# A change to a kernel

A Trainium2 kernel in raw Bass. Each change is traced through the code before it is run; then its result is given, and at the end why.

## The inputs

From the reference program:

~~~python
D_MODEL = 1024
BATCH = 1
SEQ = 1024
DEPTH = 2
CTX_LEN = 256
GRID_W = 64
ROPE_BASE = 10000.0
Q_BLOCK = 128
RMS_EPS = 1e-6
LN_EPS = 1e-5
A_WIDTH = 512
A_KERNEL = 31
B_HEADS = 4
B_HEAD_DIM = 64
B_V_DIM = 2 * B_HEAD_DIM
B_QK_COLS = B_HEADS * 2 * B_HEAD_DIM
B_WIDTH = B_HEADS * B_V_DIM
AB_IN = 2 * A_WIDTH + 2 * B_QK_COLS + B_WIDTH
AB_OUT = A_WIDTH + B_WIDTH
C_HEADS = 16
C_NOPE = 64
C_ROPE = 32
C_V = 64
C_Q_RANK = 768
C_KV_RANK = 256
C_IN = C_Q_RANK + C_KV_RANK + C_ROPE
FFN_HIDDEN = 2816
FFN_KERNEL = 3
N_EVEN = (DEPTH + 1) // 2
N_ODD = DEPTH // 2
kernel_name = 'hybrid_conv_diffattn_mla_dit_trunk'
_drawn_inputs = setup_inputs
def setup_inputs(seed: int = 0) -> dict:
    key = jax.random.key(seed)
    ks = iter(jax.random.split(key, 40))
    def nrm(shape, scale):
        return jax.random.normal(next(ks), shape, jnp.float32) * scale
    def gain(shape):
        return 1.0 + nrm(shape, 0.05)
    D = D_MODEL
    F = FFN_HIDDEN
    return {
        'x': nrm((BATCH, SEQ, D), 1.0),
        'c': nrm((BATCH, D), 1.0),
        'ctx': nrm((BATCH, CTX_LEN, D), 1.0),
        'c_ctx': nrm((D,), 1.0),
        'ada_w': nrm((DEPTH, D, 6 * D), 0.5 * D ** -0.5),
        'ada_b': nrm((DEPTH, 6 * D), 0.02),
        'norm_mix_pre': gain((DEPTH, D)),
        'norm_mix_post': gain((DEPTH, D)),
        'norm_ffn_pre': gain((DEPTH, D)),
        'norm_ffn_post': gain((DEPTH, D)),
        'ffn_w_up': nrm((DEPTH, D, 2 * F), D ** -0.5),
        'ffn_conv_w': nrm((DEPTH, FFN_KERNEL, F), FFN_KERNEL ** -0.5),
        'ffn_conv_b': nrm((DEPTH, F), 0.02),
        'ffn_w_down': nrm((DEPTH, F, D), F ** -0.5),
        'ab_w_in': nrm((N_EVEN, D, AB_IN), D ** -0.5),
        'a_conv_w': nrm((N_EVEN, A_KERNEL, A_WIDTH), A_KERNEL ** -0.5),
        'a_conv_b': nrm((N_EVEN, A_WIDTH), 0.02),
        'a_ln_g': gain((N_EVEN, A_WIDTH)),
        'a_ln_b': nrm((N_EVEN, A_WIDTH), 0.02),
        'b_lambda': nrm((N_EVEN, 4, B_HEAD_DIM), 0.1),
        'b_subln': gain((N_EVEN, B_V_DIM)),
        'ab_w_out': nrm((N_EVEN, AB_OUT, D), AB_OUT ** -0.5),
        'c_w_in': nrm((N_ODD, D, C_IN), D ** -0.5),
        'c_q_norm': gain((N_ODD, C_Q_RANK)),
        'c_kv_norm': gain((N_ODD, C_KV_RANK)),
        'c_w_uq': nrm((N_ODD, C_Q_RANK, C_HEADS * (C_NOPE + C_ROPE)), C_Q_RANK ** -0.5),
        'c_w_ukv': nrm((N_ODD, C_KV_RANK, C_HEADS * (C_NOPE + C_V)), C_KV_RANK ** -0.5),
        'c_w_out': nrm((N_ODD, C_HEADS * C_V, D), (C_HEADS * C_V) ** -0.5),
    }
def setup_inputs(seed=0):
    import zlib
    import numpy as np
    out = dict(_drawn_inputs(seed))
    spreads = {}
    factors = {'norm_mix_pre': 3.671,
     'norm_ffn_post': 2.856,
     'ffn_conv_b': 7.992,
     'a_conv_b': 7.653,
     'a_ln_g': 5.226,
     'a_ln_b': 8.0,
     'b_lambda': 7.274,
     'b_subln': 3.791,
     'c_q_norm': 8.0,
     'c_kv_norm': 3.805}
    for name, (base, spread) in spreads.items():
        noise = np.random.default_rng([zlib.crc32(name.encode()), seed]).standard_normal(out[name].shape)
        drawn = base * np.exp(spread * noise) if base else spread * noise
        out[name] = jnp.asarray(drawn.astype(out[name].dtype))
    for name, factor in factors.items():
        out[name] = (out[name] * factor).astype(out[name].dtype)
    return out
~~~

## The kernel

This version passes the check below. Parts that the changes do not touch are left out, as marked.

~~~python
import math
from collections import namedtuple
from contextlib import ExitStack, contextmanager
import numpy as np
import concourse.bass as bass
from concourse import mybir
F32 = mybir.dt.float32
F32R = mybir.dt.float32r
ALU = mybir.AluOpType
ACT = mybir.ActivationFunctionType
AX = mybir.AxisListType
P = 128
# ... lines 13 to 16 left out
SEQ = 1024
CTX = 256
T = SEQ + CTX
XT = SEQ // P
TT = T // P
# ... lines 22 to 27 left out
B_HEADS = 4
B_DIM = 64
LAMBDA_INIT = 0.8 - 0.6 * math.exp(-0.3 * 0)
C_HEADS = 16
C_NOPE = 64
# ... lines 33 to 38 left out
FT = FFN // P
# ... lines 40 to 43 left out
    def __init__(self, sem, ahead=0, step=1):
        self.sem, self.ahead, self.step = sem, ahead, step
# ... lines 46 to 48 left out
def stage(nc, name, signals, ahead=(), inherited=()):
    ahead = dict(ahead)
    handles = [nc.alloc_semaphore(name=f"{name}_{n}") for n in signals]
# ... lines 52 to 54 left out
    nc.clear_and_free_semaphores(handles + list(inherited))
# ... lines 56 to 75 left out
        self.first, self.groups, self.width, self.ks, self.ring = first, groups, width, ks, ring
# ... lines 77 to 94 left out
        src = self.ada_w[layer].rearrange("(k p) n -> p k n", p=P)
# ... lines 96 to 136 left out
class TokenTail:
# ... lines 138 to 188 left out
    def store_x(self, sp, turn, dst):
        s = self.s
        sp.wait_ge(s.x_new.sem, turn + 1)
        sp.dma_start(dst, self.x[:, turn % 3, :]).then_inc(self.x_stored[turn % 3].sem, 16)
# ... lines 193 to 291 left out
class FirstHead:
    LOADS = 6
    def __init__(self, nc, ctx):
        self.q, self.k_hi, self.k_lo = (ctx.enter_context(nc.sbuf_tensor(f"da_first_{n}", [P, 2, T], F32R))
                                        for n in ("q", "k_hi", "k_lo"))
# ... lines 297 to 302 stand in the diff
def load_heads(sp, qk, h, q, k_hi, k_lo, signal):
    rows = B_HEADS * 2 * B_DIM
# ... lines 305 to 311 left out
class FirstInputs:
    def __init__(self, nc, ctx, head):
        self.raw = ctx.enter_context(nc.sbuf_tensor("ab_raw", [P, 2, KD, P], F32))
        self.w_hi, self.w_lo = head.pieces(head.k_hi), head.pieces(head.k_lo)
# ... lines 316 to 333 left out
def first_norm(nc, inputs, silu, consts, squares, c, c_ctx, ada_w, ada_b, gain, x, ctx_rows, w_in):
# ... lines 335 to 338 left out
    with ExitStack() as ctx:
# ... lines 340 to 346 left out
        x_t = sb("x", [P, TT, D])
# ... lines 348 to 353 left out
        turned = ctx.enter_context(nc.psum_tensor("norm_turned", [P, 2, 2, BANK], F32))
# ... lines 355 to 484 left out
def project_conv_diff(nc, inputs, head, lam_vecs, h_hi, h_lo, conv_out, qk, v_rows, w_in, conv_w, conv_b, cos, sin, turn):
# ... lines 486 to 496 left out
    with ExitStack() as ctx:
# ... lines 498 to 515 left out
        qk_stored, v_stored = [s.qk0_stored, s.qk1_stored], [s.v0_stored, s.v1_stored]
# ... lines 517 to 527 left out
        def _(sp):
# ... lines 529 to 549 left out
            sp.dma_start(rows[:, 0:SEQ], src[:, 0:SEQ]).then_inc(head.conv_stored, 16)
            sp.dma_start(rows[:, SEQ:T], src[:, SEQ + HALO:T + HALO]).then_inc(head.conv_stored, 16)
        @block.scalar
        def _(act):
# ... lines 554 to 561 left out
            def hi(piece, dst):
                if piece >= 2:
                    act.wait_ge(raw_in[piece % 2].sem, 16 * (piece // 2))
                act.activation(dst, raw[:, piece % 2, :, :], ACT.Copy).then_inc(s.hi_done.sem, 1)
# ... lines 566 to 585 left out
            def first_step(i):
# ... lines 587 to 589 left out
                if i >= 2:
                    act.wait_ge(s.conv_stored.sem, 32 * (i - 1))
# ... lines 592 to 631 left out
            def values(t):
# ... lines 633 to 635 left out
                if t >= 2:
                    act.wait_ge(v_stored[t % 2].sem, 16 * (t // 2))
# ... lines 638 to 753 left out
        def _(pool):
            def store_conv(i):
                pool.wait_ge(s.conv_done.sem, i + 1)
                rows, src = conv_out[i * P:(i + 1) * P, :], conv[:, i % 2, :]
                pool.dma_start(rows[:, 0:SEQ], src[:, 0:SEQ]).then_inc(s.conv_stored.sem, 16)
                pool.dma_start(rows[:, SEQ:T], src[:, SEQ + HALO:T + HALO]).then_inc(s.conv_stored.sem, 16)
# ... lines 760 to 763 left out
                pool.wait_ge(s.qk_lo_done.sem, n + 1)
                pool.dma_start(qk[1][n * P:(n + 1) * P, :], qk_t[:, j, :]).then_inc(qk_stored[j].sem, 16)
# ... lines 766 to 772 stand in the diff
                if i >= 2:
                    store_conv(i - 2)
# ... lines 775 to 778 left out
            for t in range(2, TT):
                if t == 4:
                    store_conv(AT - 2)
                store_v(t)
# ... lines 783 to 789 stand in the diff
                i, part = divmod(piece, 4)
                j = piece % 2
# ... lines 792 to 803 left out
            def turned(i, j):
                n = i * 2 + j
                pe.wait_ge(s.copied.sem, n + 1)
                if n:
                    pe.wait_ge(s.sin_part.sem, n)
                for c in range(2):
                    mm = pe.matmul(turn_ps[:, c, :], turn[:, :], qk_t[:, j, c * BANK:(c + 1) * BANK],
                                   start=True, stop=True)
                mm.then_inc(s.turned.sem, 1)
# ... lines 813 to 849 left out
def bare_stage(nc, name, signals):
    handles = {n: nc.alloc_semaphore(name=f"{name}_{n}") for n in signals}
# ... lines 852 to 875 left out
class FirstLatents:
# ... lines 877 to 880 left out
    def __init__(self, nc, ctx, y_sum, gates, post, pre, x_old, x_new):
# ... lines 882 to 891 left out
        self.handles = [nc.alloc_semaphore(name=f"lat_{n}") for n in self.SIGNALS]
# ... lines 893 to 964 left out
class FirstWeights:
# ... lines 966 to 970 left out
        src = self.w_up.rearrange("(k p) (two f) -> p k two f", p=P, two=2)[:, :, self.GATE, 0:P]
        sp.dma_start(raw.rearrange("p (k n) -> p k n", n=P), src).then_inc(signal, 16)
    def split(self, dve, raw, loaded, rounded, done):
        dve.wait_ge(loaded, 16)
# ... lines 975 to 1156 left out
        self.groups, self.tiles = groups, sum(groups)
# ... lines 1158 to 1269 left out
def ffn_halved(nc, name, tokens, begun, plain, order, operands, prepared, lines, temps, sums, s_rows, acts, y_sum, banks,
# ... lines 1271 to 1273 left out
    N = 2 * PAIRS
    PL, PV = plain, plain // 2
    LAST = 7 * (N - PL)
# ... lines 1277 to 1298 left out
    items = [(g, f) for g in range(len(groups)) for f in range(FT)]
    def begins(g):
        return sum(groups[:g])
    with ExitStack() as ctx:
# ... lines 1303 to 1436 left out
        def _(act):
# ... lines 1438 to 1522 left out
            def split_down(j):
# ... lines 1524 to 1526 left out
                for i in range(2):
                    r = LAST + 2 + 2 * j + i
                    if j < 2:
                        act.wait_ge(s.step, r - 3 if r - 4 != LAST else r - 4)
# ... lines 1531 to 1551 left out
        def _(dve):
# ... lines 1553 to 1564 left out
            def join(n, f, t, a, b, done):
# ... lines 1566 to 1573 left out
                for i, (at_acc, m, col) in enumerate(pieces(t)):
                    dst = gate[f][:, col:col + m] if n % 2 == 0 else temps[f][:, at_acc:at_acc + m]
# ... lines 1576 to 1810 left out
        self.turned, self.product = [], []
# ... lines 1812 to 1822 left out
def diff_attention(nc, head, joined, o_heads, qk, v_rows, ident, silu, mod, ada_w, ada_b, ada_first):
    KT = T // P
    UNITS = [(u, 0) for u in range(XT)] + [(u, XT) for u in range(XT, TT)]
    NU = len(UNITS)
    ALL = B_HEADS * NU
# ... lines 1828 to 1833 left out
    def groups(n):
        first = unit(n)[1]
        return [list(range(a, min(a + 4, KT))) for a in range(first, KT, 4)]
# ... lines 1837 to 1841 left out
    def pair_at(n):
        p = (n - QP - 1) // QP
        return p if n % QP == 1 and 0 <= p < ALL // QP else None
    turn_fills, product_fill, ada_fill, released = [], [], [], []
    for n in range(ALL + QP):
        if n < ALL:
# ... lines 1848 to 1857 left out
    copies_before = [sum(map(len, turn_fills[:n + 1])) for n in range(ALL)]
    with ExitStack() as ctx:
        def sb(label, shape, dt=F32):
            return ctx.enter_context(nc.sbuf_tensor(f"da_{label}", shape, dt))
        q_st = [head.q, sb("q_stacked", [P, 2, T], F32R)]
        k_hi = [head.k_hi, sb("k_hi", [P, 2, T], F32R)]
        k_lo = [head.k_lo, sb("k_lo", [P, 2, T], F32R)]
# ... lines 1865 to 1869 left out
        lam_t = head.lam
# ... lines 1871 to 1874 left out
        t_ps = ctx.enter_context(nc.psum_tensor("da_turned", [P, 2, BANK], F32))
        s = ctx.enter_context(stage(nc, "da", [
# ... lines 1877 to 1883 stand in the diff
                       lambda g: t_ps[:, ada_fill[g] % 2, 0:D // 4], joined.mod_rows)
        block = ctx.enter_context(nc.Block())
        NEG_MAX, SUMS, INVERSE, FACTOR = 0, 2, 4, 6
        @block.sync
        def _(sp):
# ... lines 1889 to 1893 left out
            def values(h):
                if h >= 2:
                    sp.wait_ge(s.o_full.sem, (h - 1) * PAIRS)
# ... lines 1897 to 1902 stand in the diff
            m.load(sp, 1)
# ... lines 1904 to 1926 left out
        def _(act):
# ... lines 1928 to 1951 left out
            for n in range(ALL):
                if n + 1 < ALL:
# ... lines 1954 to 1956 left out
        def _(dve):
# ... lines 1958 to 1974 left out
            def combine(n):
                first, st = unit(n)[1] * P, stats[:, n % 4, :]
                a, b = e1[:, n % 3, first:T], e2[:, n % 2, first:T]
                dve.wait_ge(s.exp1.sem, n + 1)
                dve.wait_ge(s.exp2.sem, n + 1)
                dve.reciprocal(st[:, INVERSE:INVERSE + 2], st[:, SUMS:SUMS + 2]).then_inc(s.inverse.sem, 1)
                dve.wait_ge(s.inverse.sem, n + 1)
                dve.scalar_tensor_tensor(out=st[:, FACTOR:FACTOR + 1], in0=st[:, INVERSE + 1:INVERSE + 2],
                                         scalar=lam_small[:, 5:6], in1=st[:, SUMS:SUMS + 1], op0=ALU.mult,
                                         op1=ALU.mult).then_inc(s.factor.sem, 1)
                dve.wait_ge(s.factor.sem, n + 1)
                dve.scalar_tensor_tensor(out=a, in0=b, scalar=st[:, FACTOR:FACTOR + 1], in1=a, op0=ALU.mult,
                                         op1=ALU.add).then_inc(s.p_done.sem, 1)
            def output(pair):
# ... lines 1989 to 1991 left out
                dve.tensor_tensor(o_t[:, pair % 2, :], t_ps[:, product_fill[pair] % 2, 0:QP * P], pt[:, pair % 2, KT, :], ALU.mult)\
# ... lines 1993 to 2002 stand in the diff
                    m.add(dve, window(n - 1))
# ... lines 2004 to 2016 left out
        def _(pe):
            def scores(n, half):
# ... lines 2019 to 2021 left out
                if n == 0 and half == 0:
                    pe.wait_ge(head.loaded, 16 * head.LOADS)
                elif n % NU == 0 and half == 0:
                    pe.wait_ge(qk_in[j].sem, 16 * head.LOADS * (n // NU // 2 + j))
# ... lines 2026 to 2039 left out
            def turned(n, at):
                f, group = turn_fills[n][at], groups(n)[at]
                if at == 0:
                    pe.wait_ge(s.p_done.sem, n + 1)
                free(f)
                for g, kt in enumerate(group):
                    mm = pe.transpose(t_ps[:, f % 2, g * P:(g + 1) * P], e1[:, n % 3, kt * P:(kt + 1) * P],
                                      ident[:, :])
                if group[-1] == KT - 1:
                    g = len(group)
                    mm = pe.transpose(t_ps[:, f % 2, g * P:(g + 1) * P],
                                      stats[:, n % 4, INVERSE:INVERSE + 1].broadcast_to([P, P]), ident[:, :])
                mm.then_inc(s.t_full.sem, 1)
# ... lines 2053 to 2063 left out
                scores(0, half)
            for half in range(2):
# ... lines 2066 to 2075 stand in the diff
                    free(ada_fill[window(n)])
                    m.product(pe, window(n))
class JoinInputs:
    SIGNALS = ["uo0_in", "uo1_in", "small_in", "cols_in", "gates_in", "w0_in", "w1_in", "w2_in", "w3_in", "w4_in", "w5_in",
               "w6_in", "w7_in", "tail_stored", "last_row_stored"]
    def __init__(self, nc, ctx, conv_out, o_heads, ln_g, ln_b, subln, w_out, gate_rows, scale_rows, shift_rows, pre_gain,
# ... lines 2082 to 2095 left out
        self.handles = [nc.alloc_semaphore(name=f"out0_{n}") for n in self.SIGNALS]
# ... lines 2097 to 2100 left out
    def store_tails(self, sp):
        pairs, s = TT // QP, self.signals
        for at in (pairs - 2, pairs - 1):
# ... lines 2104 to 2110 left out
        for src, a in ((self.conv_out, 0), (self.o_heads, AT)):
# ... lines 2112 to 2142 left out
def join_project(nc, joined, y_hi, y_lo, post_gain, x_old, x_new, ident, first, more_hi, more_lo, even_ps, sums_ps, first_acc,
                 first_tokens):
    AT = A_WIDTH // P
    N = TT
# ... lines 2147 to 2153 left out
    with ExitStack() as ctx:
# ... lines 2155 to 2177 left out
        uo_in, w_in, loaded = joined.uo_in, joined.w_in, joined.signals
# ... lines 2179 to 2186 left out
        def _(sp):
# ... lines 2188 to 2206 left out
            sp.wait_ge(loaded.tail_stored.sem, 32)
# ... lines 2208 to 2210 left out
            for t in range(1, N + 1):
                inputs(t + 2)
                if t == N - 1:
                    sp.wait_ge(x_stored[(N - 3) % 3].sem, 16 * ((N - 3) // 3 + 1))
                    sp.wait_ge(s.h_done.sem, N - 2)
                    first.load(sp, first_raw, s.first_in.sem)
# ... lines 2217 to 2220 left out
            sp.wait_ge(loaded.last_row_stored.sem, 32)
# ... lines 2222 to 2317 left out
        def _(act):
# ... lines 2319 to 2378 left out
            act.wait_ge(loaded.small_in.sem, 48)
# ... lines 2380 to 2403 left out
        def _(dve):
# ... lines 2405 to 2439 left out
            def prepare():
                dve.wait_ge(loaded.cols_in.sem, 80)
# ... lines 2442 to 2446 left out
                dve.wait_ge(loaded.gates_in.sem, 32)
# ... lines 2448 to 2485 left out
            dve.wait_ge(loaded.small_in.sem, 48)
# ... lines 2487 to 2503 left out
            for t in range(N + 3):
                normalise(t + 1)
                centre(t + LEAD)
                if t == N:
                    dve.wait_ge(s.y_full.sem, N)
                    first.split(dve, first_raw, s.first_in.sem, s.first_hi.sem, s.first_lo.sem)
# ... lines 2510 to 2547 left out
def project_out(nc, name, y_hi, y_lo, tokens, weights, post, pre, x_old, x_new, ident, begun, late, third):
    N = tokens // P
# ... lines 2550 to 2552 left out
    with ExitStack() as ctx:
# ... lines 2554 to 2558 left out
        turned = ctx.enter_context(nc.psum_tensor(f"{name}_turned", [P, 2, BANK], F32))
        h_rows = ctx.enter_context(nc.sbuf_tensor(f"{name}_h_rows", [P, 2, KD, P], F32))
        tail = TokenTail(nc, ctx, name, s, post, pre, 2 if tokens > SEQ else 1, N, ident, None, turned, True)
        first_in = [s.first0_in, s.first1_in, s.first2_in]
# ... lines 2563 to 2573 left out
        def _(sp):
# ... lines 2575 to 2578 left out
            for t in range(N):
                if t == N - 1:
                    sp.wait_ge(s.w_used.sem, 1)
                    for h in range(begun.loads):
                        begun.load_up(sp, h, first_in[h].sem)
# ... lines 2584 to 2639 left out
        def _(act):
# ... lines 2641 to 2657 left out
            def first_split(b):
                f, kh = divmod(b, 2)
                act.wait_ge(first_in[kh].sem, 16)
# ... lines 2661 to 2768 left out
    N = TT
# ... lines 2770 to 2783 left out
    def groups(t):
        return ((0, 0, 4), (1, 4, LT), (2, LT, LT + 1)) if t < XT else ((1, QT, LT), (2, LT, LT + 1))
# ... lines 2786 to 2805 left out
        turned = ctx.enter_context(nc.psum_tensor("lat_turned", [P, 2, BANK], F32))
# ... lines 2807 to 3040 left out
def load_head(sp, h, q, k, q_parts, k_parts, signal):
    for dst, src in ((k[0], k_parts[0]), (q[0], q_parts[0]), (q[1], q_parts[1]), (k[1], k_parts[1])):
        sp.dma_start(dst[0:C_NOPE, :].bitcast(F32), src[h * C_NOPE:(h + 1) * C_NOPE, :]).then_inc(signal, 16)
    first = C_HEADS * C_NOPE + h * C_ROPE
    for dst, src in zip(q, q_parts):
        sp.dma_start(dst[C_NOPE:C_NOPE + C_ROPE, :].bitcast(F32), src[first:first + C_ROPE, :]).then_inc(signal, 16)
def load_positions(sp, k, k_parts, signal):
    for dst, src in zip(k, k_parts):
        sp.dma_start(dst[C_NOPE:C_NOPE + C_ROPE, :].bitcast(F32),
                     src[C_HEADS * C_NOPE:C_HEADS * C_NOPE + C_ROPE, :]).then_inc(signal, 16)
def project_heads(nc, q_parts, k_parts, v_rows, cq, ckv_t, k_pe, k_tail, w_first, first_w_in, w_uq, w_ukv, cos, sin, turn, q_first, k_first, first_in,
                  last_stored):
    CK, KK = C_Q_RANK // P, C_KV_RANK // P
    HD = C_NOPE + C_ROPE
    SCALE = HD ** -0.5
    k_chunks, q_chunks = token_chunks(T), token_chunks(SEQ)
    GROUP = 4
    GROUPS = C_HEADS // GROUP
    KV_W, Q_W = GROUP * 2 * C_V, GROUP * HD
    KP = len(k_chunks)
    KH, QT = C_HEADS // 2, 3 * GROUPS
    WSLOTS = 3
    items = [("k", 0), ("kpe", 0)] + [("k", j) for j in range(1, KH)] + [("v", t) for t in range(TT)]
# ... lines 3064 to 3070 stand in the diff
    def rests_before(n):
        return sum(has_rest[m] for m in range(n % 2, n, 2))
    at_pe = [n for n, (kind, _) in enumerate(items) if kind == "pe"]
    with ExitStack() as ctx:
# ... lines 3075 to 3078 left out
        wkv_hi, wkv_lo = (sb(f"wkv_{n}", [P, KK, 2, C_HEADS * C_V], F32R) for n in ("hi", "lo"))
# ... lines 3080 to 3090 left out
        s = ctx.enter_context(stage(nc, "up", [
            "x0_in", "x1_in", "w0_in", "w1_in", "tables_in", "pe_in", "x_hi", "x_split", "w_hi", "w_split", "full",
            "pe_step", "pe_sum", "q_copied", "q_turned", "q_step", "q_sum", "tile_hi", "tile_split",
            "hi_done", "lo_done", "hi0_stored", "hi1_stored", "lo0_stored", "lo1_stored"], inherited=(first_w_in,)))
# ... lines 3095 to 3108 left out
        def q_raw(m):
            g, r = divmod(m, 3)
            heads = w_raw[:, g % 2, :].rearrange("p (k h c) -> p k h c", k=CK, c=HD)
            if r == 0:
                return heads[:, :, :, C_NOPE:HD]
            return heads[:, :, 2 * (r - 1):2 * r, 0:C_NOPE]
        def q_half(w, m):
            return w[:, m % WSLOTS, :, :].rearrange("p k (h c) -> p k h c", c=C_ROPE if m % 3 == 0 else C_NOPE)
# ... lines 3117 to 3119 left out
        def _(sp):
# ... lines 3121 to 3151 left out
            for item in (("k", 0), ("kpe", 0), ("pe", 0), ("nope", 0)):
                n = items.index(item)
                sp.wait_ge(hi_stored[n % 2].sem, 16 * (n // 2 + 1))
                sp.wait_ge(lo_stored[n % 2].sem, 16 * (rests_before(n) + 1))
# ... lines 3156 to 3162 stand in the diff
        @block.tensor
        def _(pe):
            def turned(g):
                pe.wait_ge(s.q_copied.sem, g + 1)
                if g:
                    pe.wait_ge(s.q_step.sem, 2 * g)
                for a, n in q_chunks:
                    mm = pe.matmul(turn_ps[:, a:a + n], turn[:, :], q_t[:, g % 2, a:a + n], start=True, stop=True)
                mm.then_inc(s.q_turned.sem, 1)
            def bank_read(n):
                kind, j = items[n]
                if kind == "kpe":
                    pe.wait_ge(s.pe_step.sem, 1)
                elif kind == "v":
                    pe.wait_ge(s.hi_done.sem, n + 1)
                elif kind == "pe":
                    pe.wait_ge(s.q_copied.sem, j + 1)
                else:
                    pe.wait_ge(s.lo_done.sem, rests(n))
            for n, (kind, j) in enumerate(items):
# ... lines 3183 to 3194 left out
                elif kind == "kpe":
# ... lines 3196 to 3199 left out
                elif kind == "v":
                    pe.wait_ge(s.w_split.sem, GROUPS)
                    rows = slice(j * P, (j + 1) * P)
                    for a, width in token_chunks(C_HEADS * C_V):
# ... lines 3204 to 3220 left out
        def _(act):
# ... lines 3222 to 3233 left out
            def q_weights(m):
                g = m // 3
                act.wait_ge(w_in[g % 2].sem, 16 * ((GROUPS + g + 1) // 2))
                act.activation(q_half(wq_hi, m), q_raw(m), ACT.Copy).then_inc(s.tile_hi.sem, 1)
            def room(n):
                if n >= 2:
                    act.wait_ge(hi_stored[n % 2].sem, 16 * (n // 2))
                    if has_rest[n - 2]:
                        act.wait_ge(s.lo_done.sem, rests(n - 2))
            def rounded(n, src, width, rows=P, scale=1.0):
# ... lines 3244 to 3250 left out
            for n, (kind, j) in enumerate(items):
# ... lines 3252 to 3261 left out
                elif kind == "v":
                    room(n)
                    act.activation(out_hi[:, n % 2, 0:C_HEADS * C_V].bitcast(F32), src[:, 0:C_HEADS * C_V], ACT.Copy)\
# ... lines 3265 to 3267 left out
                    elif j < CK + WSLOTS:
                        q_weights(j - CK)
                else:
                    m = tile_of(kind, j)
                    if kind == "pe":
                        if j >= 2:
                            act.wait_ge(s.lo_done.sem, rests(at_pe[j - 2]))
# ... lines 3275 to 3284 left out
        def _(dve):
# ... lines 3286 to 3295 left out
            def q_weights(m):
# ... lines 3297 to 3299 left out
                if m % 3 == 2:
                    dve.wait_ge(s.tile_split.sem, m + 1)
                    dve.sem_inc(s.w_split.sem, 1)
            def room(n):
                if rests_before(n):
                    dve.wait_ge(lo_stored[n % 2].sem, 16 * rests_before(n))
                dve.wait_ge(s.hi_done.sem, n + 1)
            latents(0)
            kv_weights(0)
# ... lines 3309 to 3311 left out
            for n, (kind, j) in enumerate(items):
# ... lines 3313 to 3315 left out
                if kind == "k":
                    room(n)
                    dve.tensor_tensor(out[:, 0:T], src[:, 0:T], hi[:, 0:T], ALU.subtract)\
                       .then_inc(s.lo_done.sem, 1)
                    if j < 2:
                        kv_weights(2 + j)
                elif kind == "kpe":
# ... lines 3323 to 3333 left out
                    dve.tensor_tensor(out[0:C_ROPE, 0:T], pe_t[:, :], hi[0:C_ROPE, 0:T], ALU.subtract)\
                       .then_inc(s.lo_done.sem, 1)
                elif kind == "v":
                    if j < CK:
                        latents(KP + j)
                    elif j < CK + WSLOTS:
                        q_weights(j - CK)
                else:
                    m = tile_of(kind, j)
                    if m % 3 == 1:
# ... lines 3344 to 3352 left out
                        dve.tensor_tensor(out_lo[:, (n - 1) % 2, 0:SEQ], turned,
                                          out_hi[:, (n - 1) % 2, 0:SEQ].bitcast(F32), ALU.subtract)\
                           .then_inc(s.lo_done.sem, 1)
                    if kind == "nope":
                        room(n)
                        dve.scalar_tensor_tensor(out=out[:, 0:SEQ], in0=src[:, 0:SEQ], scalar=SCALE,
                                                 in1=hi[:, 0:SEQ], op0=ALU.mult, op1=ALU.subtract)\
                           .then_inc(s.lo_done.sem, 1)
# ... lines 3361 to 3363 left out
        def _(pool):
            for n, (kind, j) in enumerate(items[:N - LAST]):
                hi, lo = (x[:, n % 2, :].bitcast(F32) for x in (out_hi, out_lo))
                pool.wait_ge(s.hi_done.sem, n + 1)
                if kind == "v":
                    pool.dma_start(v_rows[j * P:(j + 1) * P, :], hi[:, 0:C_HEADS * C_V])\
                        .then_inc(hi_stored[n % 2].sem, 16)
                    continue
                if kind in ("k", "kpe"):
                    dst, width = k_parts, T
                    first, rows = (j * P, P) if kind == "k" else (C_HEADS * C_NOPE, C_ROPE)
                else:
                    dst, width, rows = q_parts, SEQ, P
                    first = j * P if kind == "nope" else C_HEADS * C_NOPE + j * P
                pool.dma_start(dst[0][first:first + rows, :], hi[0:rows, 0:width]).then_inc(hi_stored[n % 2].sem, 16)
                pool.wait_ge(s.lo_done.sem, rests(n))
                pool.dma_start(dst[1][first:first + rows, :], lo[0:rows, 0:width]).then_inc(lo_stored[n % 2].sem, 16)
            for m in range(2):
                pool.wait_ge(hi_stored[m].sem, 16 * len(range(m, N - LAST, 2)))
                pool.wait_ge(lo_stored[m].sem, 16 * sum(has_rest[m:N - LAST:2]))
def latent_attention(nc, y_hi, y_lo, q_parts, k_parts, v_rows, ident, w_raw, w_out, v_home, rows_home, q_first, k_first, first_in,
                     last_stored):
    HD = C_NOPE + C_ROPE
    KT = TT
    UNITS = C_HEADS * XT
    PAIRS = UNITS // 2
    PER_HEAD = XT // 2
    chunks = token_chunks(T)
    groups = (range(0, 4), range(4, 8), range(8, KT))
# ... lines 3393 to 3407 left out
    with ExitStack() as ctx:
        def sb(label, shape, dt=F32):
            return ctx.enter_context(nc.sbuf_tensor(f"mla_{label}", shape, dt))
        qs = q_first, [sb(f"q_{n}", [HD, SEQ], F32R) for n in ("hi", "lo")]
        ks = k_first, [sb(f"k_{n}", [HD, T], F32R) for n in ("hi", "lo")]
# ... lines 3413 to 3420 left out
        inv = sb("inv", [P, UNITS])
        s_ps = ctx.enter_context(nc.psum_tensor("mla_scores", [P, 2, 3 * BANK], F32))
        t_ps = ctx.enter_context(nc.psum_tensor("mla_turned", [P, 2, BANK], F32))
        s = ctx.enter_context(stage(nc, "mla", [
            "pe_in", "qk0_in", "qk1_in", "v0_in", "v1_in", "w_in", "s_full", "max", "exp", "inverted", "inv_spread", "t_full",
            "copied_vector", "copied_scalar", "o_done", "y_rounded", "y_done"], inherited=[first_in, last_stored]))
        qk_in, v_in = (s.qk0_in, s.qk1_in), (s.v0_in, s.v1_in)
        QK_LOADS = 6
        block = ctx.enter_context(nc.Block())
        @block.sync
        def _(sp):
            def head(h):
# ... lines 3433 to 3435 left out
            def values(h):
                if h >= 2:
                    sp.wait_ge(s.o_done.sem, (h - 1) * PER_HEAD)
# ... lines 3439 to 3445 stand in the diff
            values(1)
            for h in range(2, C_HEADS):
                head(h)
# ... lines 3449 to 3454 left out
        def _(pe):
            def scores(n, c):
# ... lines 3457 to 3459 left out
                if c == 0:
                    if n == 0:
                        pe.wait_ge(first_in, 16 * FIRST_LOADS)
                    elif t == 0:
# ... lines 3464 to 3475 left out
            def bank_free(f):
# ... lines 3477 to 3481 left out
                if at == PRODUCT:
                    pe.wait_ge(s.o_done.sem, pair)
# ... lines 3484 to 3486 left out
                if (unit, group) in by_vector:
                    pe.wait_ge(s.copied_vector.sem, vector)
                else:
                    pe.wait_ge(s.copied_scalar.sem, scalar)
            def turned(n, g):
                f = fill(n, g)
                if g == 0:
                    pe.wait_ge(s.exp.sem, n + 1)
                bank_free(f)
                for m, kt in enumerate(groups[g]):
                    mm = pe.transpose(t_ps[:, f % 2, m * P:(m + 1) * P], e[:, n % E_SLOTS, kt * P:(kt + 1) * P],
                                      ident[:, :])
                if n % 2 and g == 2:
                    pe.wait_ge(s.inv_spread.sem, n // 2 + 1)
                    mm = pe.transpose(t_ps[:, f % 2, 2 * P:3 * P], inv_rows[:, n // 2 % 2, :], ident[:, :])
                mm.then_inc(s.t_full.sem, 1)
            def product(pair):
# ... lines 3504 to 3507 left out
                pe.wait_ge(s.copied_vector.sem, vector)
                pe.wait_ge(s.copied_scalar.sem, scalar)
# ... lines 3510 to 3540 left out
        def _(act):
# ... lines 3542 to 3549 left out
            def turn_copy(n, g):
# ... lines 3551 to 3558 left out
                ins.then_inc(s.copied_scalar.sem, 1)
# ... lines 3560 to 3569 left out
        def _(dve):
# ... lines 3571 to 3576 left out
            def turn_copy(n, g):
# ... lines 3578 to 3581 left out
                dve.tensor_copy(pt[:, n // 2 % 2, n % 2, group[0]:group[-1] + 1, :],
                                t_ps[:, f % 2, 0:len(group) * P].rearrange("p (k n) -> p k n", n=P))\
                   .then_inc(s.copied_vector.sem, 1)
# ... lines 3585 to 3587 left out
            def output(p):
                f = product_fill(p)
                dve.wait_ge(s.t_full.sem, fills(f))
                if p >= 2:
                    dve.wait_ge(s.y_done.sem, p - 1)
# ... lines 3593 to 3597 left out
                ins.then_inc(s.o_done.sem, 1)
# ... lines 3599 to 3611 left out
        def _(pool):
# ... lines 3613 to 3620 left out
            for p in range(PAIRS):
                if p + 1 < PAIRS:
                    if p:
                        pool.wait_ge(s.y_done.sem, p)
# ... lines 3625 to 3630 left out
                pool.wait_ge(s.o_done.sem, p + 1)
                pool.tensor_copy(hi, src).then_inc(s.y_rounded.sem, 1)
                pool.wait_ge(s.y_rounded.sem, p + 1)
                pool.tensor_tensor(lo, src, hi.bitcast(F32), ALU.subtract).then_inc(s.y_done.sem, 1)
# ... lines 3635 to 3638 left out
def trunk(nc, i, consts, ropes, out):
# ... lines 3640 to 3646 left out
        first = (layer * 6 + part) * D
# ... lines 3648 to 3650 left out
    with ExitStack() as ctx:
        def sb(label, shape, dt=F32):
            return ctx.enter_context(nc.sbuf_tensor(label, shape, dt))
        ident, turn_a, turn_c = (sb(n, [P, P]) for n in ("ident", "turn_a", "turn_c"))
        silu = sb("silu", [P, KD, BLOCK])
        heads = ExitStack()
        head = FirstHead(nc, heads)
# ... lines 3658 to 3677 left out
        with ExitStack() as layer0:
# ... lines 3679 to 3695 left out
            first_w_in = nc.alloc_semaphore(name="first_w_in")
# ... lines 3697 to 3743 left out
        q_parts = [scratch(f"mla_q_{part}", C_HEADS * (C_NOPE + C_ROPE), SEQ) for part in ("hi", "lo")]
        k_parts = [scratch(f"mla_k_{part}", C_HEADS * C_NOPE + C_ROPE, T) for part in ("hi", "lo")]
        mla_v = scratch("mla_v", T, C_HEADS * C_V)
        with ExitStack() as layer1:
            first_head = ExitStack()
            q_first, k_first = ([first_head.enter_context(nc.sbuf_tensor(f"{name}_first_{part}", [C_NOPE + C_ROPE, n],
                                                                     F32R, side="right")) for part in ("hi", "lo")]
                                for name, n in (("q", SEQ), ("k", T)))
            first_in, last_stored = (nc.alloc_semaphore(name=n) for n in ("first_in", "last_stored"))
            project_heads(nc, q_parts, k_parts, mla_v, cq, ckv_t, k_pe, k_tail, w_first,
                          first_w_in, i.c_w_uq[0], i.c_w_ukv[0], ropes[2], ropes[3],
                          turn_c, q_first, k_first, first_in, last_stored)
            y_hi = layer1.enter_context(nc.sbuf_tensor("y_hi1", [P, KD, SEQ], F32R))
            y_lo = layer1.enter_context(nc.sbuf_tensor("y_lo1", [P, KD, SEQ], F32R))
            w_raw = layer1.enter_context(nc.sbuf_tensor("out1_raw", [P, KD, D], F32))
            latent_attention(nc, y_hi, y_lo, q_parts, k_parts, mla_v, ident, w_raw, i.c_w_out[0], ckv_t, w_first, q_first,
                             k_first, first_in, last_stored)
            first_head.close()
            kept.close()
            ring_hi, ring_lo = (layer1.enter_context(nc.sbuf_tensor(f"ring1_{n}", [P, 2, D], F32R)) for n in ("hi", "lo"))
            with nc.sbuf_tensor("upper1_hi", [P, 2, D], F32R) as upper_hi, nc.sbuf_tensor("upper1_lo", [P, 2, D], F32R) as upper_lo:
# ... lines 3765 to 3838 left out
~~~

## The check

Each version is built for the chip and then run in the instruction-level simulator with its race detector on. The run must end, and the outputs must be finite and agree with the reference within bounds. A version can fail by a data race, a semaphore race, a deadlock, NaN or inf, wrong values, a read of memory that it has not written, or a refusal by the build. The simulator fills memory that was never written with NaN and refuses most reads of bytes that still belong to an earlier tile.

## Change 1, to the kernel above

~~~diff
--- before.py
+++ after.py
@@ -297,6 +297,7 @@
         self.lam = ctx.enter_context(nc.sbuf_tensor("da_lam", [P, 4, B_DIM], F32))
         self.loaded = nc.alloc_semaphore(name="first_head_in")
         self.conv_stored = nc.alloc_semaphore(name="last_conv_stored")
+        self.v_stored = nc.alloc_semaphore(name="last_v_stored")
     def pieces(self, tensor):
         return tensor[:, :, :].rearrange("p a t -> p (a t)")[:, 0:2 * KD * P]\
             .rearrange("p (j k n) -> p j k n", j=2, n=P)
@@ -766,7 +767,7 @@
             def store_v(t):
                 pool.wait_ge(s.v_copied.sem, t + 1)
                 pool.dma_start(v_rows[t * P:(t + 1) * P, :], v_t[:, (t % 2) * BANK:(t % 2 + 1) * BANK])\
-                    .then_inc(v_stored[t % 2].sem, 16)
+                    .then_inc(head.v_stored if t == TT - 1 else v_stored[t % 2].sem, 16)
             for i in range(AT):
                 if i:
                     store_qk(i - 1, 1)
@@ -783,7 +784,7 @@
             pool.wait_ge(s.conv_stored.sem, 32 * (AT - 1))
             for j in range(2):
                 pool.wait_ge(qk_stored[j].sem, 32 * AT)
-                pool.wait_ge(v_stored[j].sem, 16 * TT // 2)
+                pool.wait_ge(v_stored[j].sem, 16 * len(range(j, TT - 1, 2)))
         @block.tensor
         def _(pe):
             def product(piece, between=None):
@@ -1877,7 +1878,7 @@
             "qk0_in", "qk1_in", "v0_in", "v1_in", "lam_step", "lam_exp", "lam_done",
             "s1_full", "s2_full", "max1", "max2", "exp1", "exp2", "inverse", "factor", "p_done",
             "t_full", "t_copied", "o_full", "o_out", "o0_stored", "o1_stored"] + Modulation.SIGNALS,
-            inherited=(head.loaded, head.conv_stored)))
+            inherited=(head.loaded, head.conv_stored, head.v_stored)))
         qk_in, v_in = [s.qk0_in, s.qk1_in], [s.v0_in, s.v1_in]
         o_stored = [s.o0_stored, s.o1_stored]
         m = Modulation(nc, ctx, "da", s, silu, mod, ada_w, ada_b, ada_first, ADA_GROUPS, D // 4, KD, 1,
@@ -1897,6 +1898,7 @@
                 sp.dma_start(v[:, h % 2, :, :], v_rows.rearrange("(t p) n -> p t n", p=P)[:, :, h * P:(h + 1) * P])\
                   .then_inc(v_in[h % 2].sem, 16)
             sp.wait_ge(head.conv_stored, 32)
+            sp.wait_ge(head.v_stored, 16)
             values(0)
             m.load(sp, 0)
             next_head(1)
@@ -1993,10 +1995,10 @@
                    .then_inc(s.o_out.sem, 1)
             maxima(0)
             for n in range(ALL + QP + 1):
+                if n < ALL:
+                    combine(n)
                 if n + 1 < ALL:
                     maxima(n + 1)
-                if n < ALL:
-                    combine(n)
                 if n and pair_at(n - 1) is not None:
                     output(pair_at(n - 1))
                 if n and window(n - 1) is not None:
@@ -2066,10 +2068,10 @@
                 scores(1, half)
             for n in range(ALL + QP):
                 for at in range(3):
+                    if n < ALL and at < len(groups(n)):
+                        turned(n, at)
                     if n + 2 < ALL and at < 2:
                         scores(n + 2, at)
-                    if n < ALL and at < len(groups(n)):
-                        turned(n, at)
                 if pair_at(n) is not None:
                     product(pair_at(n))
                 if window(n) is not None:
@@ -3064,7 +3066,7 @@
     for g in range(GROUPS):
         items += [("pe", g), ("nope", 2 * g), ("nope", 2 * g + 1)]
     N = len(items)
-    LAST = 2
+    LAST = 3
     has_rest = [kind != "v" for kind, _ in items]
     def rests(n):
         return sum(has_rest[:n + 1])
@@ -3156,7 +3158,7 @@
             load_positions(sp, k_first, k_parts, first_in)
             load_head(sp, 0, q_first, k_first, q_parts, k_parts, first_in)
             for n in range(N - LAST, N):
-                first = items[n][1] * P
+                first = items[n][1] * P + (C_HEADS * C_NOPE if items[n][0] == "pe" else 0)
                 for dst, src, done, value in ((q_parts[0], out_hi, s.hi_done, n + 1), (q_parts[1], out_lo, s.lo_done, rests(n))):
                     sp.wait_ge(done.sem, value)
                     sp.dma_start(dst[first:first + P, :], src[:, n % 2, 0:SEQ].bitcast(F32)).then_inc(last_stored, 16)
@@ -3439,7 +3441,7 @@
                 sp.dma_start(v[:, h % 2, :, :],
                              v_rows.rearrange("(t p) n -> p t n", p=P)[:, :, h * C_V:(h + 1) * C_V])\
                   .then_inc(v_in[h % 2].sem, 16)
-            sp.wait_ge(last_stored, 64)
+            sp.wait_ge(last_stored, 96)
             values(0)
             load_positions(sp, ks[1], k_parts, s.pe_in.sem)
             head(1)
~~~

### Trace

1. The hunks in order.
 - `FirstHead`: new semaphore `head.v_stored`.
 - `store_v`: the store of t = TT-1 signals `head.v_stored` instead of `v_stored[1]`.
 - End of the pool block: the wait on `v_stored[j]` becomes `16 * len(range(j, TT - 1, 2))`.
 - `diff_attention` stage: `head.v_stored` joins `inherited`.
 - sp in `diff_attention`: `sp.wait_ge(head.v_stored, 16)` before `values(0)`.
 - dve: `combine(n)` moves ahead of `maxima(n + 1)`.
 - pe: `turned(n, at)` moves ahead of `scores(n + 2, at)`.
 - `project_heads`: `LAST` goes from 2 to 3, which touches the pool loop, the sp loop, `out_hi`, `out_lo`, `hi_stored`, `lo_stored`, `last_stored`.
 - sp tail loop: row offset for a "pe" item.
 - `latent_attention`: the `last_stored` wait goes from 64 to 96.

2. Counts of `v_stored`. T = 1280 and TT = 10. Slot 1 is stored for t = 1, 3, 5, 7, 9; t = 9 now signals elsewhere, so `v_stored[1]` ends at 64. ACT's `values(t)` waits `16 * (t // 2)`: for t = 9 that is 64, given by t = 1, 3, 5, 7. For t = 8 slot 0 needs 64 from 0, 2, 4, 6. At the end, j = 0 waits 16 * 5 = 80 (t = 0 to 8) and j = 1 waits 16 * 4 = 64. All can be met. The conditional expression inside `then_inc` picks one handle, and `head.v_stored` is a raw handle, as `head.conv_stored` is.

3. Does anything read v_rows before the last store lands? `values(0)` reads all ten row tiles of v_rows after `sp.wait_ge(head.v_stored, 16)`. The store adds 16, and the Trainium skill's DMA page says that only the full 16 means that the data has landed. The DRAM side is closed by that line.

4. Does the SBUF side hold? sp's writes of v and head 1 come after the wait. The exponentials of unit 0 into e1 and e2 have no printed wait on `head.v_stored`: their scores wait on `head.loaded`. Whether e1, e2 or another early buffer lies over v_t depends on allocations which are left out. This stays an unproved risk.

5. dve order in `diff_attention`. Trip n = 0: `maxima(0)` runs before the loop, then `combine(0)` waits `exp1` and `exp2` at 1. These need only the maxima of unit 0, so no wait turns back on `maxima(1)`. A middle trip n: exp(n) needs maxima(n), issued in trip n-1 after `combine(n - 1)`. `combine(n)` then finishes and `maxima(n + 1)` follows. Could stats or e2 be overwritten? The slots are n % 4 and n % 2; `maxima(n + 1)` still comes after `combine(n - 1)`, so the former ordering survives. At n = ALL - 1 `combine` runs and `maxima` is skipped, and the output calls follow as before.

6. pe order. `scores(n + 2, 0)` now comes after `turned(n, 0)`, which waits `p_done` at n + 1. That needs exp(n), hence scores(n), issued at trip n - 2 or in the prologue. `maxima(n + 1)` needs scores(n + 1), issued in trip n - 1, so it is already ahead of `turned(n, 0)`. ACT's body at lines 1928-1956 is left out; since the older order put `scores(n + 2, 0)` ahead of `turned(n, 0)`, the new order makes the transposes wait for less. The order of the fills among `turned`, `product` and the modulation is unchanged, so the `free(f)` numbers still agree. For context units `groups(n)` has one group, and the `at < len(groups(n))` guard keeps it so. No cycle appears in the printed lines.

7. Items of `project_heads`. GROUPS = 4 and KH = 8. Index 0 is k0, 1 is kpe, 2 to 8 are k1 to k7, 9 to 18 are v0 to v9. From 19 on each group takes three: pe at 19, 22, 25, 28. So N = 31, and the last three are 28 = ("pe", 3), 29 = ("nope", 6), 30 = ("nope", 7). With LAST = 3 the pool loop `items[:N - LAST]` covers 0 to 27, and sp stores 28, 29 and 30.

8. Rows of the new sp store. Pool writes a pe item at `C_HEADS * C_NOPE + j * P`. The sp expression gives 3 * 128 + 1024 for item 28, the same place. Six stores of 16 make 96, which the new wait in `latent_attention` names. These agree.

9. Slots. Stores use `out_hi[:, n % 2]` and `out_lo[:, n % 2]`. Formerly the two sp items were 29 and 30, one per slot, with nothing after either in its slot. Now 28 and 30 share slot 0. What tells the writers of item 30 that the store of 28 is done? The dve branch for "nope" calls `room(n)`, whose line is `dve.wait_ge(lo_stored[n % 2].sem, 16 * rests_before(n))`.

10. Numbers for n = 30. `rests_before(30)` sums `has_rest` over even m below 30: 0, 2, 4, 6, 8, then no v item, then 20, 22, 24, 26, 28. That is 10, so the wait is for 160. Increments of `lo_stored[0]` come from pool only, for even items with a rest below 28: 0, 2, 4, 6, 8, 20, 22, 24, 26, which is 9, giving 144. Item 28's low store signals `last_stored` on sp. The wait can never be met.

11. Could another line supply the missing 16? The `stage` call for "up" passes only `inherited=(first_w_in,)` and no `ahead`. The printed sp stores go to `last_stored`, and its lines on `lo_stored` are waits. Lines 3121-3151 of sp are left out, but they precede the head-0 loads; a store of item 28 there would double the one in the loop. For n = 29 slot 1 needs odd items below 29 (up to 27), all stored by pool, so that trip passes.

12. ACT's `room(30)` asks `hi_stored[0]` for 16 * 15 = 240, while pool gives even items 0 to 26, 14 stores, 224. Its call for nope items is in left-out lines, but it would block as well. Pool's end waits, `16 * len(range(m, N - LAST, 2))`, are 224 on both slots and are met. sp then waits on `lo_done` at `rests(30)`, which dve never signals, so the stage cannot end.

13. Weighing. The stuck wait for item 30 is certain on every schedule: 160 asked, 144 available, shown entirely by printed lines. The possible overlay of v_t in step 4 would come earlier in the run but is unproved. The forecast is a deadlock in `project_heads`.

Verdict before the run: it deadlocks (chance of passing: 2 in 100).

### Result

The version deadlocked.

~~~text
DeadlockException: Deadlock detected!
simulate(): machine quiescent with 5 timeline(s) still parked — deadlock:
  Core 0: ACT is stuck at I-18817 (EventSemaphore, just before kernel.py:3247): up_hi0_stored (Sem120) is 224 and must be >= 240. Everything found on this core that adds to it has run; PL I-19058 (DMACopy, kernel.py:3380) is the last in program order.
  Core 0: DVE is stuck at I-18969 (EventSemaphore, just before kernel.py:3360): up_lo0_stored (Sem122) is 144 and must be >= 160. Everything found on this core that adds to it has run; PL I-19060 (DMACopy, kernel.py:3382) is the last in program order.
  Core 0: PL is stuck at I-19083 (EventSemaphore, just before kernel.py:55): barrier_Pool_Activation_PE_DVE_SP_gather (Sem96) is 1 and must be >= 4. ACT I-19074 (Drain, just after kernel.py:3247) would add 1, but comes 3 instructions after I-18817, where ACT is stuck; 30 more instructions would add to it.
  Core 0: PE is stuck at I-19077 (EventSemaphore, just after kernel.py:63): barrier_Pool_Activation_PE_DVE_SP_release (Sem97) is 0 and must be >= 1. PL I-19084 (EventSemaphore, just before kernel.py:55) would add 4, but comes 1 instruction after I-19083, where PL is stuck; 7 more instructions would add to it.
  Core 0: SP is stuck at I-17832 (DMACopy, kernel.py:3164): up_hi_done (Sem154) is 30 and must be >= 31. ACT I-18818 (Activation, kernel.py:3247) would add 1, but comes 1 instruction after I-18817, where ACT is stuck.
~~~

## Trying a fix

Steps 10 and 12 found this. Sem122 stands at 144 of 160 for DVE and Sem120 at 224 of 240 for ACT, because item 28's stores signal `last_stored`. The repair must make those two stores report to slot 0; SP, Pool and PE only wait behind.

~~~diff
--- before.py
+++ after.py
@@ -3160,7 +3160,9 @@
             for n in range(N - LAST, N):
                 first = items[n][1] * P + (C_HEADS * C_NOPE if items[n][0] == "pe" else 0)
-                for dst, src, done, value in ((q_parts[0], out_hi, s.hi_done, n + 1), (q_parts[1], out_lo, s.lo_done, rests(n))):
+                for dst, src, done, value, slot in ((q_parts[0], out_hi, s.hi_done, n + 1, hi_stored[n % 2].sem),
+                                                    (q_parts[1], out_lo, s.lo_done, rests(n), lo_stored[n % 2].sem)):
                     sp.wait_ge(done.sem, value)
-                    sp.dma_start(dst[first:first + P, :], src[:, n % 2, 0:SEQ].bitcast(F32)).then_inc(last_stored, 16)
+                    sp.dma_start(dst[first:first + P, :], src[:, n % 2, 0:SEQ].bitcast(F32))\
+                      .then_inc(slot if n + 2 < N else last_stored, 16)
         @block.tensor
         def _(pe):
@@ -3442,5 +3444,5 @@
                              v_rows.rearrange("(t p) n -> p t n", p=P)[:, :, h * C_V:(h + 1) * C_V])\
                   .then_inc(v_in[h % 2].sem, 16)
-            sp.wait_ge(last_stored, 96)
+            sp.wait_ge(last_stored, 64)
             values(0)
             load_positions(sp, ks[1], k_parts, s.pe_in.sem)
~~~

Item 28 now brings `hi_stored[0]` to 240 and `lo_stored[0]` to 160 before item 30 writes slot 0; items 29 and 30 give `last_stored` 64. The new risk is two engines adding to one semaphore. The `room` waits for item 28, likely in left-out lines, order SP's additions after Pool's, so Pool's end waits stay safe. The unproved reuse of v_t remains. A pass is likely. Chance of passing: 80 in 100.

The patched version stopped with an error in the simulator.

~~~text
RuntimeError: Attempt to update semaphore #120 up_hi0_stored but it's being used by a software dma
~~~

### A second try, on top of the first

The stuck waits are not in the new message, but the first patch fell short: it let the wrong queue signal. Semaphore #120 is `up_hi0_stored`. Pool's `pool.dma_start` stores of items 0 to 26 on slot 0 already add to it as software DMAs. The patched SP loop then added item 28's store, issued by `sp.dma_start`, and the simulator refuses that update. The `lo_stored[0]` signal has the same slip and would be refused next. With SP issuing its stores, item 28 therefore needs semaphores that Pool's software DMAs do not raise. `last_stored` would mix its two stores with those of items 29 and 30, so two stage signals are used. ACT and DVE wait for 16 on them before item 30; Pool's 224 and 144 were already required before item 28, by left-out calls of `room`, likely.

~~~diff
--- before.py
+++ after.py
@@ -3094,5 +3094,6 @@
             "x0_in", "x1_in", "w0_in", "w1_in", "tables_in", "pe_in", "x_hi", "x_split", "w_hi", "w_split", "full",
             "pe_step", "pe_sum", "q_copied", "q_turned", "q_step", "q_sum", "tile_hi", "tile_split",
-            "hi_done", "lo_done", "hi0_stored", "hi1_stored", "lo0_stored", "lo1_stored"], inherited=(first_w_in,)))
+            "hi_done", "lo_done", "hi0_stored", "hi1_stored", "lo0_stored", "lo1_stored",
+            "pe_hi_stored", "pe_lo_stored"], inherited=(first_w_in,)))
         x_in, w_in = (s.x0_in, s.x1_in), (s.w0_in, s.w1_in)
         hi_stored, lo_stored = (s.hi0_stored, s.hi1_stored), (s.lo0_stored, s.lo1_stored)
@@ -3160,6 +3161,6 @@
             for n in range(N - LAST, N):
                 first = items[n][1] * P + (C_HEADS * C_NOPE if items[n][0] == "pe" else 0)
-                for dst, src, done, value, slot in ((q_parts[0], out_hi, s.hi_done, n + 1, hi_stored[n % 2].sem),
-                                                    (q_parts[1], out_lo, s.lo_done, rests(n), lo_stored[n % 2].sem)):
+                for dst, src, done, value, slot in ((q_parts[0], out_hi, s.hi_done, n + 1, s.pe_hi_stored.sem),
+                                                    (q_parts[1], out_lo, s.lo_done, rests(n), s.pe_lo_stored.sem)):
                     sp.wait_ge(done.sem, value)
                     sp.dma_start(dst[first:first + P, :], src[:, n % 2, 0:SEQ].bitcast(F32))\
@@ -3242,5 +3243,8 @@
             def room(n):
                 if n >= 2:
-                    act.wait_ge(hi_stored[n % 2].sem, 16 * (n // 2))
+                    if n - 2 >= N - LAST:
+                        act.wait_ge(s.pe_hi_stored.sem, 16)
+                    else:
+                        act.wait_ge(hi_stored[n % 2].sem, 16 * (n // 2))
                     if has_rest[n - 2]:
                         act.wait_ge(s.lo_done.sem, rests(n - 2))
@@ -3306,5 +3310,7 @@
                     dve.sem_inc(s.w_split.sem, 1)
             def room(n):
-                if rests_before(n):
+                if n - 2 >= N - LAST:
+                    dve.wait_ge(s.pe_lo_stored.sem, 16)
+                elif rests_before(n):
                     dve.wait_ge(lo_stored[n % 2].sem, 16 * rests_before(n))
                 dve.wait_ge(s.hi_done.sem, n + 1)
~~~

Each new semaphore gets one SP store of 16 and has one wait for 16, so item 30 overwrites slot 0 only after item 28 has landed. `last_stored` still ends at 64, matching `latent_attention`. Two more semaphores are allocated, which is a small count risk. A later fault that the deadlock hid, such as a race in the last stages or over v_t, remains possible but unproved. Chance of passing: 86 in 100.

The patched version passed the check.

The run confirms that two SP-only semaphores end the deadlock; the patched version was not run on a chip. It cures the fault: item 30 overwrites slot 0 after item 28's stores have landed. "The repair must make those two stores report to slot 0" is false, since semaphores of their own suffice. Given up is item 28's place in `last_stored`. The refusal of `lo_stored[0]` was never run, and the `room` calls for item 28 were guessed from left-out lines.

## Why change 1 failed

The rule comes from the code: a slot wait may count only the stores that signal its semaphore. With `LAST = 2`, Pool stored item 28 and signalled both of slot 0's semaphores, so the counts in both `room` functions held.

The first try showed a second rule, which comes from the simulator's refusal: a semaphore used by Pool's software DMAs cannot also be updated by a DMA that SP issues.

A chip would hang on the failing version too (not run): the Trainium skill's page on hangs names unsatisfiable semaphore waits as a cause.

The trace in hindsight. The forecast was right. Steps 9 and 10 decided it, and both hold. Step 12 errs at "sp then waits on `lo_done` at `rests(30)`": SP stops one wait earlier, on `hi_done`, 30 against 31, because ACT stops before its item-30 copy. Step 12 left ACT's call for nope items to unseen lines; the message confirms it. Step 4's overlay of v_t rested on left-out allocations; the patched version keeps that change and passed the race detector, so the doubt closes for the simulator only. Step 6 rested partly on ACT's unseen body; the run got past it.

To carry over. When a change moves a store of a ring slot to another queue and semaphore, recount every later wait on that slot's old semaphore, and check whether a later item reuses the slot: two moved items filled separate slots here, a third did not. Give the moved store a semaphore that its new queue may signal.
